# A change to a kernel

A Trainium2 kernel in raw Bass. Each change is traced through the code before it is run; then its result is given, and at the end why.

## The inputs

From the reference program:

~~~python
D_MODEL = 1024
BATCH = 1
SEQ = 2048
DEPTH = 1
MIX_WIDTH = D_MODEL
RET_WIDTH = MIX_WIDTH // 2
CONV_WIDTH = MIX_WIDTH - RET_WIDTH
RET_HEADS = 4
RET_HEAD_DIM = RET_WIDTH // RET_HEADS
CHUNK = 128
CONV_KERNEL = 31
MEM_LEN = 256
XATTN_HEADS = 4
XATTN_HEAD_DIM = D_MODEL // XATTN_HEADS
D_FF = 4 * D_MODEL
ROPE_THETA = 10000.0
EPS = 1e-6
IN_COLS = 4 * RET_WIDTH + 2 * CONV_WIDTH
kernel_name = "hybrid_retention_conformer_xattn_block"
_drawn_inputs = setup_inputs
def setup_inputs(seed: int = 0) -> dict:
    key = jax.random.key(seed)
    ks = jax.random.split(key, 24)
    f32 = jnp.float32
    def nrm(k, shape, scale):
        return jax.random.normal(k, shape, f32) * scale
    def gain(k, shape):
        return 1.0 + 0.05 * jax.random.normal(k, shape, f32)
    g0 = 1.0 - 2.0 ** (-5.0 - np.arange(RET_HEADS, dtype=np.float32))
    base_logit = jnp.asarray(np.log(g0) - np.log1p(-g0), f32)
    return {
        "x": jax.random.normal(ks[0], (BATCH, SEQ, D_MODEL), f32),
        "mem": jax.random.normal(ks[1], (BATCH, MEM_LEN, D_MODEL), f32),
        "positions": jnp.broadcast_to(jnp.arange(SEQ, dtype=jnp.int32), (BATCH, SEQ)),
        "mix_norm_w": gain(ks[2], (DEPTH, D_MODEL)),
        "w_in": nrm(ks[3], (DEPTH, D_MODEL, IN_COLS), D_MODEL ** -0.5),
        "ret_decay_f": base_logit[None] + 0.1 * jax.random.normal(ks[4], (DEPTH, RET_HEADS), f32),
        "ret_decay_b": base_logit[None] + 0.1 * jax.random.normal(ks[5], (DEPTH, RET_HEADS), f32),
        "ret_gn_w": gain(ks[6], (DEPTH, RET_WIDTH)),
        "ret_gn_b": nrm(ks[7], (DEPTH, RET_WIDTH), 0.02),
        "conv_w": nrm(ks[8], (DEPTH, CONV_KERNEL, 1, CONV_WIDTH), CONV_KERNEL ** -0.5),
        "conv_b": nrm(ks[9], (DEPTH, CONV_WIDTH), 0.02),
        "conv_ln_w": gain(ks[10], (DEPTH, CONV_WIDTH)),
        "conv_ln_b": nrm(ks[11], (DEPTH, CONV_WIDTH), 0.02),
        "w_out": nrm(ks[12], (DEPTH, MIX_WIDTH, D_MODEL), MIX_WIDTH ** -0.5),
        "xattn_norm_w": gain(ks[13], (DEPTH, D_MODEL)),
        "mem_norm_w": gain(ks[14], (DEPTH, D_MODEL)),
        "w_xq": nrm(ks[15], (DEPTH, D_MODEL, D_MODEL), D_MODEL ** -0.5),
        "w_xkv": nrm(ks[16], (DEPTH, D_MODEL, 2 * D_MODEL), D_MODEL ** -0.5),
        "w_xo": nrm(ks[17], (DEPTH, D_MODEL, D_MODEL), D_MODEL ** -0.5),
        "mlp_norm_w": gain(ks[18], (DEPTH, D_MODEL)),
        "w_ff1": nrm(ks[19], (DEPTH, D_MODEL, D_FF), D_MODEL ** -0.5),
        "w_ff2": nrm(ks[20], (DEPTH, D_FF, D_MODEL), D_FF ** -0.5),
        "final_norm_w": gain(ks[21], (D_MODEL,)),
    }
def setup_inputs(seed=0):
    import zlib
    import numpy as np
    out = dict(_drawn_inputs(seed))
    spreads = {}
    factors = {'ret_gn_w': 2.829,
     'ret_gn_b': 7.245,
     'conv_b': 3.812,
     'conv_ln_b': 6.903,
     'xattn_norm_w': 8.0,
     'mem_norm_w': 8.0,
     'mlp_norm_w': 6.601}
    for name, (base, spread) in spreads.items():
        noise = np.random.default_rng([zlib.crc32(name.encode()), seed]).standard_normal(out[name].shape)
        drawn = base * np.exp(spread * noise) if base else spread * noise
        out[name] = __import__('jax').numpy.asarray(drawn.astype(out[name].dtype))
    for name, factor in factors.items():
        out[name] = (out[name] * factor).astype(out[name].dtype)
    return out
~~~

## The kernel

This version passes the check below. Parts that the changes do not touch are left out, as marked.

~~~python
from contextlib import ExitStack
import numpy as np
import concourse.bass as bass
from concourse import mybir
F32 = mybir.dt.float32
F32R = mybir.dt.float32r
I32 = mybir.dt.int32
ALU = mybir.AluOpType
ACT = mybir.ActivationFunctionType
AX = mybir.AxisListType
P = 128
ROPE_THETA = 10000.0
# ... lines 13 to 15 left out
def build(nc, x, mem, positions, mix_norm_w, w_in, ret_decay_f, ret_decay_b, ret_gn_w, ret_gn_b,
          conv_w, conv_b, conv_ln_w, conv_ln_b, w_out, xattn_norm_w, mem_norm_w,
          w_xq, w_xkv, w_xo, mlp_norm_w, w_ff1, w_ff2, final_norm_w, rope_freq, out):
    S, D = x.shape[1], x.shape[2]
    M = mem.shape[1]
    KT = D // P
    NC = 512
    NS = S // NC
    HALF = S // 2
# ... lines 25 to 27 left out
    CT = CW // P
    TAPS = conv_w.shape[1]
    PAD = TAPS // 2
    HEADS = ret_decay_f.shape[1]
    HD = R // HEADS
    CH = S // P
    XH = 4
    XHD = D // XH
    FF = w_ff1.shape[2]
    FG = FF // D
    KSCALE = float(HD) ** -0.5
# ... lines 39 to 52 stand in the diff
    BP = len(SPLIT)
    PB = GP // 4
    G_HALF0 = HEADS * GP
    G_XO = NH * KT
    G_FF = G_XO + NH * KT
    G_PER_HALF = G_FF + FG * 2 * NH * KT
    J_HALF0 = HEADS * BP
# ... lines 60 to 66 left out
    proj_d = nc.dram_tensor("proj_d", [16, P, S], F32).ap()
    conv_d = nc.dram_tensor("conv_d", [CT, P, S], F32).ap()
    y_d = nc.dram_tensor("y_d", [KT, P, S], F32).ap()
    wqk_d = nc.dram_tensor("wqk_d", [XH, 2, P, KT, M], F32).ap()
    vwo_d = nc.dram_tensor("vwo_d", [2, KT, P, D], F32).ap()
    tab_d = nc.dram_tensor("tab_d", [2, P, S], F32).ap()
    es = ExitStack()
    with es:
        def sem(name):
            return es.enter_context(nc.semaphore(name))
        def alloc(stack, name, shape, dt):
            return stack.enter_context(nc.sbuf_tensor(name, shape, dt))
        ident = alloc(es, "ident", [P, P], F32)
        mean_mat = alloc(es, "mean_mat", [P, P], F32)
        sel = alloc(es, "sel", [P, P], F32)
        vec = alloc(es, "vec", [P, 60], F32)
        taps = alloc(es, "taps", [P, TAPS * CT], F32)
        cols = alloc(es, "cols", [P, 8], F32)
        eps, freq, half_pi, io_c = cols[:, 0:1], cols[:, 1:2], cols[:, 2:3], cols[:, 3:5]
        dec = alloc(es, "dec", [P, 2, HEADS], F32)
        lg = alloc(es, "lg", [P, 6, 2, HEADS], F32)
        zeta = alloc(es, "zeta", [P, 2, HEADS], F32)
        gch = alloc(es, "gch", [P, 2, HEADS], F32)
        junk = alloc(es, "junk", [P, 8], F32)
        mx, nb, sm, ri = (alloc(es, n, [P, 8], F32) for n in ("mx", "nb", "sm", "ri"))
        rt, rtx, nrt = (alloc(es, n, [P, 8], F32) for n in ("rt", "rtx", "nrt"))
        alloc(es, "to_4096", [P, 16], F32)
        with ExitStack() as over:
            wraw = alloc(over, "wraw", [P, 2, KT, P], F32)
        wrr = alloc(es, "wrr", [P, 2, KT, P], F32R)
        whi = alloc(es, "whi", [P, 2, KT, P], F32R)
        wlo = alloc(es, "wlo", [P, 2, KT, P], F32R)
        V_MIX, V_MEM, V_XN, V_MLP, V_FIN, V_CB, V_LNW, V_LNB, V_GNW, V_GNB = 0, 8, 16, 24, 32, 40, 44, 48, 52, 56
        ps = es.enter_context(nc.psum_tensor("ps", [P, 8, NC], F32))
        with ExitStack() as s1:
            xhi = alloc(s1, "xhi", [P, KT, NS, NC], F32R)
            xlo = alloc(s1, "xlo", [P, KT, NS, NC], F32R)
            mhi = alloc(s1, "mhi", [P, KT, M], F32R)
            mlo = alloc(s1, "mlo", [P, KT, M], F32R)
            with ExitStack() as s0:
                xt = alloc(s0, "xt", [P, 2, 4, D], F32)
                memt = alloc(s0, "memt", [P, 2, D], F32)
# ... lines 109 to 114 stand in the diff
            with ExitStack() as over:
                pos_i = alloc(over, "pos_i", [P, NC], I32)
# ... lines 117 to 124 stand in the diff
                return alloc(s2, name, list(shape), dt)
            qb_, qsb, vb, gb = (b2(n) for n in ("q_in", "q_sw", "v_in", "g_in"))
            q_rot_b, k_rot_b, q_f, q_b = (b2(n) for n in ("q_rot", "k_rot", "q_f", "q_b"))
            k_tok, v_tok, v_f, v_b = (b2(n, (P, CH, P)) for n in ("k_tok", "v_tok", "v_f", "v_b"))
            sT = b2("sT", (P, CH, P))
            io_t = sT[:, 0:3, :]
            y_b = b2("y_b", (P, NS, NC))
            st_f = b2("st_f", (P, CH, P))
            dmask = b2("dmask", (P, HEADS, P))
            xi_f, xi_b = b2("xi_f", (P, HEADS, P)), b2("xi_b", (P, HEADS, P))
            rec = b2("rec", (P, NC))
            st_b = b2("st_b", (P, CH, P))
            io_s = b2("io_s", (P, 2, P))
            cos_t, sin_t = b2("cos_t"), b2("sin_t")
            kb_, ksb = b2("k_in"), b2("k_sw")
            sg = b2("sg", (P, NS, NC))
            w1 = b2("w1", (P, 2, NC))
            cv = b2("cv", (P, CT, NC))
            cv_w = b2("cv_w", (P, 2, NC))
            cv_r = b2("cv_r", (P, NC))
        with ExitStack() as s3:
            def b3(name, shape, dt=F32, stack=s3):
                return alloc(stack, name, list(shape), dt)
            with ExitStack() as over:
                y_stage = b3("y_stage", (P, KT, NH, NC), F32, over)
            bhi, ahi, alo = (b3(n, (P, KT, NH, NC), F32R) for n in ("bhi", "ahi", "alo"))
            with ExitStack() as over:
                zfin = b3("zfin", (P, KT, NH, NC), F32, over)
            blo = b3("blo", (P, KT, NH, NC), F32R)
            res = b3("res", (P, KT, NH, NC))
            with ExitStack() as over:
                xs = b3("xs", (P, 2, 8, P), F32, over)
            wb = b3("wb", (P, 2, KT, P), F32R)
            rows = b3("rows", (P, 2, D))
            rstd = b3("rstd", (P, NH, NC))
            sq = b3("sq", (P, 2, NC))
            ssq = b3("ssq", (P, NH, NC))
            z = b3("z", (P, 2, NC))
            pr = sq[:, :, :].rearrange("p u (t m) -> p u t m", t=2)
            Y_ORDER = [4, 5, 6, 7, 0, 1, 2, 3]
            REGION = ((wrr, wb), (whi, wlo))
# ... lines 166 to 170 left out
        w_hi = sem("w_hi")
        w_ready = sem("w_ready")
        mm_done = sem("mm_done")
# ... lines 174 to 181 left out
        conv_step, acc_st = sem("conv_step"), sem("acc_st")
        st_st = [sem(f"st_st{n}") for n in range(NS)]
        kv_hi = sem("kv_hi")
        wt_hi, o_mm, m_mm = sem("wt_hi"), sem("o_mm"), sem("m_mm")
# ... lines 186 to 193 left out
        def wait_alone(eng, which, value):
            eng.wait_ge(which, value)
            eng.sem_inc(passed, 1)
# ... lines 197 to 206 left out
        tab_in, tab, tab_sin, tab_st = (sem(n) for n in ("tab_in", "tab", "tab_sin", "tab_st"))
        dec_in, iot, dec_dve, dec_act = (sem(n) for n in ("dec_in", "iot", "dec_dve", "dec_act"))
        l_tab, dpos, dlin, zero_st = sem("l_tab"), sem("dpos"), sem("dlin"), sem("zero_st")
# ... lines 210 to 212 left out
        v2 = sem("v2")
# ... lines 214 to 235 left out
        def _(sp):
            def load_weights(j, slot, src):
                sp.wait_ge(w_ready, j + 1)
                sp.dma_start(wraw[:, slot, :, :], src.rearrange("(k p) m -> p k m", p=P)).then_inc(w_full[slot], 16)
            def load_x(n):
                for t in range(4):
                    at = n * NC + t * P
                    sp.dma_start(xt[:, n % 2, t, :], x[0, at:at + P, :]).then_inc(x_in[n % 2][t], 16)
            load_x(0)
            def columns(slot, src):
                sp.dma_start(wraw[:, slot, :, :], src.rearrange("(k p) m -> p k m", p=P)).then_inc(w_full[slot], 16)
# ... lines 247 to 253 stand in the diff
                columns(1, w_xkv[0, :, bass.ds((KT + 2 * c) * P, P)])
            def proj_loads(c):
                split_of(c, "V0")
                columns(1, in_cols(c, "a"))
                split_of(c, "b")
                columns(0, w_xkv[0, :, bass.ds((KT + 2 * c + 1) * P, P)])
# ... lines 260 to 281 stand in the diff
            load_x(1)
            first_values(0)
            sp.dma_start(freq[:, :], rope_freq).then_inc(tab_in, 16)
            sp.dma_start(dec[:, 0, :], ret_decay_f[0:1, :].to_broadcast([P, HEADS])).then_inc(dec_in, 16)
            sp.dma_start(dec[:, 1, :], ret_decay_b[0:1, :].to_broadcast([P, HEADS])).then_inc(dec_in, 16)
            sp.wait_ge(xt_mm, KT)
# ... lines 288 to 291 left out
            with sp.Fori(1, HEADS) as c:
                sp.wait_ge(mm_done, GP * (c - 1) + GI["T1"] + 2)
                columns(0, in_cols(c, "b"))
                split_of(c - 1, "g")
# ... lines 296 to 298 left out
            def load_k(h):
                sp.dma_start(kb_[:, :], proj_d[4 + h]).then_inc(l_k, 16)
                sp.dma_start(ksb[0:H2, :], proj_d[4 + h, H2:P]).then_inc(l_ks, 16)
                sp.dma_start(ksb[H2:P, :], proj_d[4 + h, 0:H2]).then_inc(l_ks, 16)
# ... lines 303 to 307 left out
                sp.dma_start(qsb[H2:P, :], proj_d[h, 0:H2]).then_inc(l_qs, 16)
            def load_g(h):
                sp.dma_start(gb[:, :], proj_d[12 + h]).then_inc(l_g, 16)
            def load_conv(n):
                sp.dma_start(cv[:, :, :], conv_chunk(conv_d, n)).then_inc(c_in, 16)
            def conv_chunk(d, n):
# ... lines 314 to 327 stand in the diff
            load_g(0)
            for n in range(NS):
                sp.wait_ge(st_st[n], 1 + 16 * 4 * HEADS)
            leave_phase(sp)
            sp.wait_ge(phase, 5 * 1)
# ... lines 333 to 336 left out
            load_k(1)
# ... lines 338 to 341 left out
            for h in range(HEADS):
# ... lines 343 to 345 left out
                if h + 2 < HEADS:
                    sp.wait_ge(k_rot, h + 2)
                    load_k(h + 2)
# ... lines 349 to 361 left out
                sp.dma_start(y_d[h, :, n * NC:S], y_b[:, n:NS, :].rearrange("p a b -> p (a b)")).then_inc(y_st, 16)
# ... lines 363 to 370 left out
            for h in range(2):
# ... lines 372 to 394 left out
                sp.wait_ge(w_ready, J + KT + 2)
                sp.wait_ge(xr_mm, 16 * h + 16)
                load_keys(0)
                sp.wait_ge(mm_done, G + G_XO)
# ... lines 399 to 406 left out
                for i in range(2, KT // 2):
                    for s in range(2):
                        sp.wait_ge(mm_done, G + G_XO + 4 * (i - 2) + (4 if i == 2 else 2 * s + 2))
                        load_values(i, s)
                sp.wait_ge(mm_done, G + G_XO + 12)
                with sp.Fori(0, FG) as g:
                    with sp.Fori(0, KT // 2) as i:
                        for s in range(2):
                            load_weights(J + J_FF + 16 * g + 2 * i + s, s,
                                         w_ff1[0, :, bass.ds((KT * g + 2 * i + s) * P, P)])
                    with sp.Fori(0, KT // 2) as i:
                        for s in range(2):
                            load_weights(J + J_FF + 16 * g + KT + 2 * i + s, s,
                                         w_ff2[0, bass.ds(g * D, D), bass.ds((2 * i + s) * P, P)])
        @block.gpsimd
        def _(pool):
# ... lines 423 to 433 left out
            pool.memset(junk[:, 2:3], 0.0).then_inc(w_ready, 2)
            def split_weights(j, full, slot, used, which=mm_done):
                pool.wait_ge(w_full[slot], full)
                if used is not None:
                    wait_alone(pool, which, used)
                pool.tensor_scalar(whi[:, slot, :, :], wraw[:, slot, :, :], 1.0, 0.0, ALU.mult, ALU.add).then_inc(w_hi, 1)
                pool.wait_ge(w_hi, j + 1)
                pool.tensor_tensor(wlo[:, slot, :, :], wraw[:, slot, :, :], whi[:, slot, :, :],
                                   ALU.subtract).then_inc(w_ready, 1)
            def proj_split(c, name, used, which=mm_done):
                split_weights(BP * c + SPLIT[name], 16 * FILLS * c + 16 * NTH[name] + 16, SLOT[name], used, which)
            def done(c, item):
                return GP * c + GI[item] + 1
# ... lines 447 to 451 left out
            proj_split(0, "b", None)
            pool.wait_ge(x_rc, 2)
            pool.tensor_scalar(memt[:, 1, :], memt[:, 1, :], rx[:, 17:18], None, ALU.mult).then_inc(x_high, 1)
            scale_x(1, 3)
            proj_split(0, "V0", None)
            scale_x(2, 4)
            scale_x(3, 5)
            def proj_splits(c):
# ... lines 460 to 471 stand in the diff
                proj_split(c, "b", 1 + 2 * c, m_mm)
                proj_split(c, "V0", done(c - 1, "g3"))
                proj_splits(c)
            leave_phase(pool)
            def swapped_k(h):
                pool.wait_ge(l_ks, 32 * h + 32)
                pool.tensor_tensor(ksb[:, :], ksb[:, :], sin_t[:, :], ALU.mult).then_inc(p_ks, 1)
            def swapped_q(h):
                pool.wait_ge(l_qs, 32 * h + 32)
                pool.tensor_tensor(qsb[:, :], qsb[:, :], sin_t[:, :], ALU.mult).then_inc(p_qs, 1)
            def decayed_q(h):
                pool.wait_ge(q_rot, h + 1)
                if not isinstance(h, int) or h:
                    pool.wait_ge(y_mm, 4 * h)
                for dst, xi in ((q_f, xi_f), (q_b, xi_b)):
                    pool.tensor_tensor(dst[:, :].rearrange("p (c q) -> p c q", q=P),
                                       q_rot_b[:, :].rearrange("p (c q) -> p c q", q=P),
                                       xi[:, bass.ds(h, 1), :].to_broadcast([P, CH, P]), ALU.mult).then_inc(p_qf, 1)
# ... lines 490 to 493 left out
            def gated(h):
                for i in range(4):
                    pool.wait_ge(gate, 4 * h + i + 1)
                    pool.wait_ge(y_aff, 4 * h + i + 1)
                    dst = y_stage[:, HEADS - 1, i, :] if isinstance(h, int) and h == HEADS - 1 and i < NH else y_b[:, i, :]
# ... lines 499 to 503 left out
            pool.wait_ge(l_tab, 32)
            swapped_k(0)
            pool.wait_ge(mm_done, G_HALF0)
            pool.wait_ge(bank_free, G_HALF0 + G0)
# ... lines 508 to 518 left out
            pool.tensor_tensor(qsb[:, :], qsb[:, :], sin_t[:, :], ALU.mult).then_inc(p_qs, 1)
# ... lines 520 to 522 left out
            for s in range(2):
                split_weights(J_HALF0 + s, 16 * FILLS * HEADS + 16, s, G_HALF0)
# ... lines 525 to 557 left out
        def _(pe):
            def gemm(bank, slot, hi, lo, n, before=None, order=range(KT), block=None, whi=whi, wlo=wlo):
                o = ps[:, bank, 0:n]
                if block is not None:
                    pe.wait_ge(w_hi, block + 1)
                for k in order:
                    if before is not None:
                        before(k)
                    nc.tensor.matmul(o, whi[:, slot, k, :], hi(k), start=(k == order[0]), stop=False)
                    nc.tensor.matmul(o, whi[:, slot, k, :], lo(k), start=False, stop=False)
                if block is not None:
                    pe.wait_ge(w_ready, block + 3)
                for k in order:
                    last = nc.tensor.matmul(o, wlo[:, slot, k, :], hi(k), start=False, stop=(k == order[-1]))
                last.then_inc(mm_done, 1)
# ... lines 573 to 577 left out
            pe.transpose(ps[:, 5, 0:TAPS * CT], trow[0:TAPS * CT, :],
                         ident[0:TAPS * CT, 0:TAPS * CT]).then_inc(vec_mm, 1)
# ... lines 580 to 597 left out
            def flat(w, slot):
                return w[:, slot, :, :].rearrange("p k m -> p (k m)")
            def projections(c):
                def bank_taken(g):
                    if not isinstance(c, int) or g >= 4:
                        pe.wait_ge(proj_free[g % 4], PB * c + g // 4)
                def columns(name, n):
                    g = GI[f"{name}{n}"]
                    bank_taken(g)
                    gemm(g % 4, SLOT[name], lambda k: xhi[:, k, n, :], lambda k: xlo[:, k, n, :], NC,
                         block=BP * c + SPLIT[name] if n == 0 else None)
                def memory(name):
                    g = GI[name]
                    bank_taken(g)
                    gemm(g % 4, SLOT[name], lambda k: mhi[:, k, :], lambda k: mlo[:, k, :], M, block=BP * c + SPLIT[name])
# ... lines 613 to 629 stand in the diff
                    pe.wait_ge(w_full[slot], 16 * FILLS * c + 16 * NTH[f"Q{r}"] + 16)
                    for half in range(2):
                        bank_taken(g + half)
                        for k in range(4):
                            tr = pe.transpose(ps[:, (g + half) % 4, k * P:(k + 1) * P], wraw[:, slot, 4 * half + k, :], ident[:, :])
                        tr.then_inc(mm_done, 1)
                def keys_in(r):
                    slot, first, last = SLOT[f"Q{r}"], r == 0, r == 1
                    bank_left(pe, c, f"T{r}", 1)
                    bank_left(pe, c, f"K{r}")
                    kh, kl = khl[:, r, 0, :], khl[:, r, 1, :]
                    for k in range(KT):
                        if r == 0 and k % 2 == 0:
                            pe.wait_ge(pre_lo, 1 + 8 * c + k // 2 + 1)
                        high, low = (flat(w, slot)[:, k * P:(k + 1) * P] for w in (whi, wlo))
                        o = ps[:, 4 + k // 2, (k % 2) * M:(k % 2 + 1) * M]
                        nc.tensor.matmul(o, high, kh, start=first and k % 2 == 0, stop=False)
                        nc.tensor.matmul(o, high, kl, start=False, stop=False)
                        mm = nc.tensor.matmul(o, low, kh, start=False, stop=last and k % 2 == 1)
                    mm.then_inc(m_mm, 1)
                for item in ORDER:
                    kind, n = item[0], int(item[1])
                    if isinstance(c, int):
                        if item == "b0":
                            turn_x(0, 0, 2)
                            pe.wait_ge(xt_free, KT)
                        elif item == "b1":
# ... lines 657 to 664 left out
                    elif kind == "O":
# ... lines 666 to 670 left out
                    else:
                        columns(kind, n)
# ... lines 673 to 676 left out
            def key_tokens(h):
                pe.wait_ge(k_rot, h + 1)
                for i in range(4):
                    for c in range(4):
                        cc = 4 * i + c
                        last = pe.transpose(ps[:, 4 + i, c * P:(c + 1) * P], k_rot_b[:, cc * P:(cc + 1) * P], ident[:, :])
                    last.then_inc(kt_mm, 1)
            def value_tokens(h):
                pe.wait_ge(l_v, 16 * h + 16)
                for i in range(4):
                    pe.wait_ge(kt_ev, 4 * h + i + 1)
                    for c in range(4):
                        cc = 4 * i + c
                        last = pe.transpose(ps[:, 4 + i, c * P:(c + 1) * P], vb[:, cc * P:(cc + 1) * P], ident[:, :])
                    last.then_inc(vt_mm, 1)
            def core(h):
                pe.wait_ge(v2, 2 * h + 1)
# ... lines 694 to 696 left out
                for i in range(4):
                    for c in range(4):
                        cc = 4 * i + c
                        last = pe.matmul(ps[:, i, c * P:(c + 1) * P], k_tok[:, cc, :], v_f[:, cc, :], start=True, stop=True)
                    last.then_inc(kvf_mm, 1)
                pe.wait_ge(v2, 2 * h + 2)
                if not isinstance(h, int) or h:
                    pe.wait_ge(y_mul, 1 + 4 * h)
                for i in reversed(range(4)):
                    for c in range(4):
                        cc = 4 * i + c
                        last = pe.matmul(ps[:, 4 + i, c * P:(c + 1) * P], k_tok[:, cc, :], v_b[:, cc, :], start=True, stop=True)
                    last.then_inc(kvb_mm, 1)
                pe.wait_ge(q_rot, h + 1)
                pe.wait_ge(f_scan, 15 * h + 15)
                for i in range(4):
                    for c in range(4):
                        cc = 4 * i + c
                        last = pe.matmul(ps[:, i, c * P:(c + 1) * P], k_rot_b[:, cc * P:(cc + 1) * P],
                                         q_rot_b[:, cc * P:(cc + 1) * P], start=True, stop=True)
                    last.then_inc(s_mm, 1)
                pe.wait_ge(b_scan, 15 * h + 15)
                pe.wait_ge(p_qf, 2 * h + 2)
                for i in range(4):
                    pe.wait_ge(s_ev, 4 * h + i + 1)
                    for c in range(4):
# ... lines 723 to 726 left out
                        last = pe.matmul(o, st_b[:, cc, :], q_b[:, cc * P:(cc + 1) * P], start=False, stop=True)
                    last.then_inc(y_mm, 1)
# ... lines 729 to 731 left out
            def norms(h):
                pe.wait_ge(c_in, 16 * h + 16)
                pe.wait_ge(cen, 4 * h + 4)
                for c in range(CT):
                    last = pe.matmul(ps[:, 1, :], mean_mat[:, :], cv[:, c, :], start=(c == 0), stop=(c == CT - 1))
                last.then_inc(c_me, 1)
# ... lines 738 to 766 left out
            for h in range(2):
# ... lines 768 to 799 left out
                def scores(U):
                    hh, u = U // 4, U % 4
                    n = u // 2
                    high, low = (w[:, :, :, :].rearrange("p s k m -> p (s k m)") for w in REGION[hh % 2])
# ... lines 804 to 810 left out
                    for t in range(2):
                        o = ps[:, 4 + U % 2, t * M:(t + 1) * M]
                        tt = 2 * (u % 2) + t
                        for k in range(KT):
# ... lines 815 to 819 left out
                            last = pe.matmul(o, b, high[:, k * M:(k + 1) * M], start=False, stop=(k == KT - 1))
                    last.then_inc(sc_mm, 1)
                def turn_probs(U):
                    pe.wait_ge(p_nrm, 2 * (16 * h + U) + 2)
                    pe.wait_ge(pt_lo, 16 * h + U + 1)
                    for m in range(2):
                        for t in range(2):
                            last = pe.transpose(ps[:, 6 + U % 2, (2 * m + t) * P:(2 * m + t + 1) * P],
                                                pr[:, U % 2, t, m * P:(m + 1) * P], ident[:, :])
                    last.then_inc(pt_mm, 1)
                def token_sums():
                    pe.wait_ge(ss_done, 2 + Q_PER_HALF * h + 16)
                    pe.wait_ge(xr_cp, 16 * h + 16)
                    for n in range(NH):
                        for t in range(4):
                            last = pe.matmul(ps[:, 7, 4 * n + t:4 * n + t + 1], ssq[:, n, t * P:(t + 1) * P],
                                             mean_mat[:, 0:1], start=True, stop=True)
                    last.then_inc(n_mm, 2)
# ... lines 838 to 842 left out
                def out_product(i, idx):
# ... lines 844 to 847 left out
                    high, low = REGION[i % 2]
                    gemm(idx, s, lambda k: ahi[:, k, n, :], lambda k: alo[:, k, n, :], NC,
                         (lambda k: pe.wait_ge(pt_lo, 16 * h + 4 * (k // 2) + 4 + 2 * n)) if i == 0 and s == 0 else None,
                         whi=high, wlo=low)
# ... lines 852 to 881 left out
                for n in range(NH):
                    pe.wait_ge(zf, 16 * h + (16 if h == 0 else 8 * n + 8))
                    for t in range(4):
# ... lines 885 to 887 left out
                        for k in range(KT):
                            last = pe.transpose(ps[:, 4 + 2 * (t % 2) + k // 4, (k % 4) * P:(k % 4 + 1) * P],
                                                zfin[:, k, n, t * P:(t + 1) * P], ident[:, :])
                            if k % 4 == 3:
                                last.then_inc(f_tr, 1)
# ... lines 893 to 898 left out
        def _(act):
# ... lines 900 to 906 left out
            act.dma_start(trow[0:TAPS * CT, :], conv_w.rearrange("a t b (c p) -> (a t b c) p", p=P)).then_inc(vec_in, 16)
# ... lines 908 to 910 left out
            def square(src, to, done):
                if done >= 2:
                    act.wait_ge(x_sq, done - 1)
                act.activation(sqj[:, done % 2, :], src, ACT.Square, accum_out=ssx[:, to:to + 1]).then_inc(x_sq, 1)
# ... lines 915 to 918 left out
            def root(first, last, count):
                act.wait_ge(x_sq, count)
                act.activation(rx[:, first:last], ssx[:, first:last], ACT.Sqrt, bias=eps[:, :], scale=1.0 / D).then_inc(x_rt, 1)
# ... lines 922 to 947 left out
            with act.Fori(0, HEADS) as c:
                def evacuated(name, n):
                    g = GI[f"{name}{n}"]
                    act.wait_ge(mm_done, GP * c + g + 1)
                    return ps[:, g % 4, :], proj_free[g % 4]
                def store(name, tile, *chunks):
                    for n in chunks:
                        if name == "q":
                            bank_left(act, c, f"a{n}")
                        else:
                            act.wait_ge(st_st[n], 1 + 64 * c + 16 * "qkvg".index(name))
                        src, left = evacuated(name, n)
                        act.activation(st[:, n, :], src, ACT.Copy).then_inc(left, 1)
                        bank_left(act, c, f"{name}{n}")
                        act.dma_start(proj_d[tile + c, :, n * NC:(n + 1) * NC], st[:, n, :]).then_inc(st_st[n], 16)
                def gate(n):
                    act.wait_ge(st_st[n], 1 + 64 * c)
                    src, left = evacuated("b", n)
                    act.activation(st[:, n, :], src, ACT.Sigmoid).then_inc(left, 1)
                def high(name, dst):
                    g = GI[name]
                    act.wait_ge(mm_done, GP * c + g + 1)
                    act.activation(dst, ps[:, g % 4, 0:M], ACT.Copy).then_inc(kv_hi, 1)
                def query_high(r):
                    slot, g = SLOT[f"Q{r}"], GI[f"T{r}"]
                    for half in range(2):
                        act.wait_ge(mm_done, GP * c + g + half + 1)
                        act.activation(whi[:, slot, 4 * half:4 * half + 4, :].rearrange("p k m -> p (k m)"),
                                       ps[:, (g + half) % 4, :], ACT.Copy).then_inc(wt_hi, 1)
# ... lines 977 to 986 left out
                def made(first):
                    for m in range(first, first + 2):
                        made_high(m)
                    for m in range(first, first + 2):
                        made_store(m)
                act.wait_ge(tab_st, 1 + 32 * c)
                wait_alone(act, m_mm, 1 + 2 * c)
                act.dma_start(pos_i[:, :], positions[0:1, bass.ds(c * NC, NC)].to_broadcast([P, NC])).then_inc(tab_in, 16)
                gate(0)
                gate(1)
                wait_alone(act, o_mm, 1 + 2 * c)
                high("V0", vhl[:, 0, 0, :])
                gate(2)
                gate(3)
                act.wait_ge(tab, 9 * c + 9)
                act.activation(ang[:, :], ang[:, :], ACT.Sin).then_inc(tab_sin, 1)
                act.activation(turns[:, :], turns[:, :], ACT.Sin, bias=half_pi[:, :], scale=-1.0).then_inc(tab_sin, 1)
                act.wait_ge(tab_sin, 2 * c + 2)
# ... lines 1005 to 1034 stand in the diff
                for d, xi in ((0, xi_f), (1, xi_b)):
                    s = lg[:, 5, d, h:h + 1]
                    act.activation(xi[:, h, :], io_s[:, d, :], ACT.Exp, scale=s).then_inc(dec_act, 1)
                    act.activation(zeta[:, d, h:h + 1], io_c[:, d:d + 1], ACT.Exp, scale=s).then_inc(dec_act, 1)
            act.activation(gch[:, :, :], lg[:, 5], ACT.Exp, scale=float(P)).then_inc(dec_act, 1)
            def key_evac(h):
# ... lines 1041 to 1049 left out
            def weighted_values(h):
                act.wait_ge(vt_ev, 4 * h + 4)
                if not isinstance(h, int) or h:
                    wait_alone(act, kvb_mm, 4 * h)
                act.activation(v_f[:, :, :], v_tok[:, :, :], ACT.Copy, scale=zeta[:, 0, bass.ds(h, 1)]).then_inc(v2, 1)
                act.activation(v_b[:, :, :], v_tok[:, :, :], ACT.Copy, scale=zeta[:, 1, bass.ds(h, 1)]).then_inc(v2, 1)
            def affine(h):
                for i in range(4):
                    wait_alone(act, y_mul, 1 + 4 * h + i + 1)
                    act.activation(y_b[:, i, :], y_b[:, i, :], ACT.Identity, bias=vec[:, bass.ds(V_GNB + h, 1)],
                                   scale=vec[:, bass.ds(V_GNW + h, 1)]).then_inc(y_aff, 1)
# ... lines 1061 to 1069 left out
            def spreads(h):
                if not isinstance(h, int) or h:
# ... lines 1072 to 1138 left out
            for h in range(2):
                G = G_HALF0 + G_PER_HALF * h
                H = H_PER_HALF * h
                Q = Q_PER_HALF * h
                def residual(i, u, hb, qb, norm, order=S_FIRST, half=None):
                    for idx, (s, n) in enumerate(order):
# ... lines 1145 to 1149 left out
                        act.activation(bhi[:, 2 * i + s, n, :], res[:, 2 * i + s, n, :], ACT.Copy,
                                       scale=vec[:, bass.ds(norm + 2 * i + s, 1)]).then_inc(hi_done, 1)
# ... lines 1152 to 1191 left out
                if h == 0:
                    act.wait_ge(mm_done, G + G_FF + 32 * (FG - 1) + 16)
                    for k in Y_ORDER:
                        act.dma_start(y_stage[:, k, :, :].rearrange("p a b -> p (a b)"), y_d[k, :, HALF:S]).then_inc(y_in[k], 16)
# ... lines 1196 to 1202 left out
                if h == 0:
                    act.wait_ge(mm_done, G + G_PER_HALF)
# ... lines 1205 to 1222 left out
        def _(dve):
# ... lines 1224 to 1230 left out
            dve.tensor_copy(taps[:, :], ps[:, 5, 0:TAPS * CT]).then_inc(vec_ok, 1)
# ... lines 1232 to 1257 left out
            dve.memset(upad[:, 0:PAD], 0.0).then_inc(pad_ok, 1)
            dve.memset(upad[:, PAD + S:], 0.0).then_inc(pad_ok, 1)
# ... lines 1260 to 1273 left out
            with dve.Fori(0, HEADS) as c:
                def gated(n):
                    g = GI[f"a{n}"]
                    bank_left(dve, c, f"b{n}")
                    dve.wait_ge(mm_done, GP * c + g + 1)
                    dve.tensor_tensor(upad[:, PAD + n * NC:PAD + (n + 1) * NC], ps[:, g % 4, :], st[:, n, :],
                                      ALU.mult).then_inc(proj_free[g % 4], 1)
                def low(name, order, hl):
                    g = GI[name]
                    dve.wait_ge(kv_hi, 4 * c + order + 1)
                    dve.tensor_tensor(hl[:, 1, :], ps[:, g % 4, 0:M], hl[:, 0, :], ALU.subtract).then_inc(proj_free[g % 4], 1)
                def query_low(r):
                    slot, g = SLOT[f"Q{r}"], GI[f"T{r}"]
                    for half in range(2):
                        cut = slice(4 * half, 4 * half + 4)
                        dve.wait_ge(wt_hi, 4 * c + 2 * r + half + 1)
                        dve.tensor_tensor(wlo[:, slot, cut, :].rearrange("p k m -> p (k m)"), ps[:, (g + half) % 4, :],
                                          whi[:, slot, cut, :].rearrange("p k m -> p (k m)"), ALU.subtract).then_inc(proj_free[(g + half) % 4], 1)
                def made_low(m):
                    dve.wait_ge(pre_hi, 8 * c + m + 1)
                    dve.tensor_tensor(pst[:, m % 2, 1, :], ps[:, 4 + m % 4, :], pst[:, m % 2, 0, :], ALU.subtract).then_inc(pre_lo, 1)
                def tap(t):
                    src = upad[:, t:t + S]
                    dve.wait_ge(conv_step, 1 + TAPS * c + t)
                    if t == 0:
                        dve.wait_ge(acc_st, 1 + 16 * c)
                        ins = dve.tensor_scalar(acc[:, :], src, taps[:, bass.ds(c, 1)], vec[:, bass.ds(V_CB + c, 1)],
                                                ALU.mult, ALU.add)
                    else:
                        ins = dve.scalar_tensor_tensor(out=acc[:, :], in0=src, scalar=taps[:, bass.ds(CT * t + c, 1)],
                                                       in1=acc[:, :], op0=ALU.mult, op1=ALU.add)
                    ins.then_inc(conv_step, 1)
# ... lines 1306 to 1308 left out
                dve.wait_ge(conv_step, 1 + TAPS * c)
                low("V0", 0, vhl[:, 0])
# ... lines 1311 to 1321 left out
                gated(0)
                gated(1)
                low("V1", 1, vhl[:, 1])
                gated(2)
                gated(3)
                bank_left(dve, c, "a3")
# ... lines 1328 to 1346 stand in the diff
            dve.sem_inc(bank_free, G_HALF0 + G0)
            leave_phase(dve)
            def decay_masks():
                dve.wait_ge(iot, 5)
                dve.tensor_scalar(io_t[:, 1, :], io_t[:, 0, :], 0.0, None, ALU.max).then_inc(dpos, 1)
# ... lines 1352 to 1357 left out
                                                  in1=dmask[:, h, :], op0=ALU.mult, op1=ALU.add), 11 + h)
                dve.wait_ge(dec_act, 2 + 4 * HEADS + 1)
                step(dve.tensor_scalar(zeta[:, :, :], zeta[:, :, :], KSCALE, None, ALU.mult), 11 + HEADS)
            def rotate_k(h):
                dve.wait_ge(l_k, 16 * h + 16)
                dve.tensor_tensor(kb_[:, :], kb_[:, :], cos_t[:, :], ALU.mult).then_inc(r_k, 1)
                dve.wait_ge(r_k, h + 1)
                dve.wait_ge(p_ks, h + 1)
                dve.tensor_tensor(k_rot_b[:, :], kb_[:, :], ksb[:, :], ALU.add).then_inc(k_rot, 1)
            def rotate_q(h):
                dve.wait_ge(l_q, 16 * h + 16)
                dve.tensor_tensor(qb_[:, :], qb_[:, :], cos_t[:, :], ALU.mult).then_inc(r_q, 1)
                dve.wait_ge(r_q, h + 1)
                dve.wait_ge(p_qs, h + 1)
                dve.tensor_tensor(q_rot_b[:, :], qb_[:, :], qsb[:, :], ALU.add).then_inc(q_rot, 1)
            def scans(h):
                dve.wait_ge(y_mm, 4 * h)
                for c in range(CH - 1):
# ... lines 1376 to 1378 left out
                    dve.scalar_tensor_tensor(out=st_f[:, c + 1, :], in0=st_f[:, c, :], scalar=gch[:, 0, bass.ds(h, 1)],
                                             in1=ps[:, c // 4, (c % 4) * P:(c % 4 + 1) * P],
                                             op0=ALU.mult, op1=ALU.add).then_inc(f_scan, 1)
                for m in range(CH - 1):
# ... lines 1383 to 1386 left out
                    dve.scalar_tensor_tensor(out=st_b[:, c - 1, :], in0=st_b[:, c, :], scalar=gch[:, 1, bass.ds(h, 1)],
# ... lines 1388 to 1417 left out
            dve.wait_ge(l_tab, 32)
# ... lines 1419 to 1452 left out
            for h in range(2):
                G = G_HALF0 + G_PER_HALF * h
                H = H_PER_HALF * h
                Q = Q_PER_HALF * h
                def residual(i, g, hb, qb, norm, order=S_FIRST, half=None):
                    for idx, (s, n) in enumerate(order):
                        e = 4 * i + idx
                        m = 2 * i + s
                        dve.wait_ge(mm_done, g + e + 1)
# ... lines 1462 to 1523 left out
                def hidden(g):
                    with dve.Fori(0, KT // 2) as i:
                        for s in range(2):
                            for n in range(NH):
                                e = 4 * i + 2 * s + n
                                gg = G + G_FF + 32 * g + e
                                dve.wait_ge(mm_done, gg + 1)
# ... lines 1531 to 1537 left out
                def add_hidden(g, squares):
                    with dve.Fori(0, KT // 2) as i:
                        for s in range(2):
                            for n in range(NH):
# ... lines 1542 to 1544 left out
                                dve.wait_ge(mm_done, gg + 1)
# ... lines 1546 to 1596 left out
~~~

## The check

Each version is built for the chip and then run in the instruction-level simulator with its race detector on. The run must end, and the outputs must be finite and agree with the reference within bounds. A version can fail by a data race, a semaphore race, a deadlock, NaN or inf, wrong values, a read of memory that it has not written, or a refusal by the build. The simulator fills memory that was never written with NaN and refuses most reads of bytes that still belong to an earlier tile.

## Change 1, to the kernel above

~~~diff
--- before.py
+++ after.py
@@ -39,14 +39,14 @@
     XSCALE = float(XHD) ** -0.5
     assert HD == P and CT == HEADS == XH == NS == 4 and KT == 8 and NH == 2 and M == 2 * P and TAPS == 31
     COL = {"q": 0, "k": 4, "v": 8, "g": 12, "a": 16, "b": 20}
-    ORDER = ["b0", "b1", "V0", "b2", "b3", "a0", "a1", "V1", "a2", "a3", "q0", "q1", "K0", "q2", "q3",
-             "k0", "K1", "k1", "k2", "O0", "k3", "v0", "O1", "v1", "T0", "v2", "M0", "v3",
-             "g0", "T1", "g1", "M1", "g2", "g3"]
+    ORDER = ["b0", "b1", "V0", "b2", "b3", "a0", "a1", "V1", "a2", "a3", "q0", "q1", "O0", "q2", "q3",
+             "k0", "k1", "O1", "k2", "k3", "v0", "v1", "K0", "T0", "v2", "M0", "v3",
+             "g0", "g1", "K1", "T1", "g2", "M1", "g3"]
     GI, GP = {}, 0
     for item in ORDER:
         GI[item] = GP
         GP += {"O": 0, "M": 0, "T": 2}.get(item[0], 1)
-    SLOT = {"b": 0, "V0": 1, "a": 1, "V1": 0, "q": 0, "K0": 1, "k": 1, "K1": 0, "O0": 0, "v": 0, "O1": 1, "Q0": 1, "g": 1, "Q1": 0}
+    SLOT = {"b": 0, "V0": 1, "a": 1, "V1": 0, "q": 0, "O0": 1, "k": 1, "O1": 0, "v": 0, "K0": 1, "Q0": 1, "g": 1, "K1": 0, "Q1": 0}
     NTH = {name: [m for m in SLOT if SLOT[m] == s].index(name) for name, s in SLOT.items()}
     FILLS = 7
     SPLIT = {name: i for i, name in enumerate(m for m in SLOT if m[0] != "Q")}
@@ -109,6 +109,9 @@
                 vrow, trow = alloc(s0, "vrow", [P, P], F32), alloc(s0, "trow", [P, P], F32)
                 sqj = alloc(s0, "sqj", [P, 2, D], F32)
                 ssx, rx = alloc(s0, "ssx", [P, 18], F32), alloc(s0, "rx", [P, 18], F32)
+            upad = alloc(s1, "upad", [P, S + 2 * PAD + 2], F32)
+            acc = alloc(s1, "acc", [P, S], F32)
+            alloc(s1, "k_room", [P, 2528], F32)
             vhl = alloc(s1, "vhl", [P, 2, 2, M], F32R)
             with ExitStack() as over:
                 khl = alloc(over, "khl", [P, 2, 2, M], F32R)
@@ -117,8 +120,6 @@
             ang = alloc(s1, "ang", [P, NC], F32)
             turns = alloc(s1, "turns", [P, NC], F32)
             pst = alloc(s1, "pst", [P, 2, 2, NC], F32R)
-            upad = alloc(s1, "upad", [P, S + 2 * PAD + 2], F32)
-            acc = alloc(s1, "acc", [P, S], F32)
             st = alloc(s1, "st", [P, NS, NC], F32)
         with ExitStack() as s2:
             def b2(name, shape=(P, S), dt=F32):
@@ -247,7 +248,7 @@
             def rows_of(slot, src):
                 sp.dma_start(wraw[:, slot, :, :].rearrange("p k m -> p (k m)"), src).then_inc(w_full[slot], 16)
             def split_of(c, name):
-                sp.wait_ge(w_ready, BP * c + SPLIT[name] + 3)
+                wait_alone(sp, w_ready, BP * c + SPLIT[name] + 3)
             def in_cols(c, name):
                 return w_in[0, :, bass.ds((c + COL[name]) * P, P)]
             def first_values(c):
@@ -260,22 +261,22 @@
                 split_of(c, "V1")
                 columns(0, in_cols(c, "q"))
                 split_of(c, "a")
+                rows_of(1, w_xo[0, bass.ds(2 * c * P, P), :])
+                split_of(c, "O0")
+                columns(1, in_cols(c, "k"))
+                split_of(c, "q")
+                rows_of(0, w_xo[0, bass.ds((2 * c + 1) * P, P), :])
+                split_of(c, "O1")
+                columns(0, in_cols(c, "v"))
+                split_of(c, "k")
                 columns(1, w_xkv[0, :, bass.ds(2 * c * P, P)])
                 split_of(c, "K0")
-                columns(1, in_cols(c, "k"))
-                split_of(c, "q")
+                columns(1, w_xq[0, :, bass.ds(2 * c * P, P)])
+                split_of(c, "v")
                 columns(0, w_xkv[0, :, bass.ds((2 * c + 1) * P, P)])
-                split_of(c, "K1")
-                rows_of(0, w_xo[0, bass.ds(2 * c * P, P), :])
-                split_of(c, "O0")
-                columns(0, in_cols(c, "v"))
-                split_of(c, "k")
-                rows_of(1, w_xo[0, bass.ds((2 * c + 1) * P, P), :])
-                split_of(c, "O1")
-                columns(1, w_xq[0, :, bass.ds(2 * c * P, P)])
                 sp.wait_ge(mm_done, GP * c + GI["T0"] + 2)
                 columns(1, in_cols(c, "g"))
-                split_of(c, "v")
+                split_of(c, "K1")
                 columns(0, w_xq[0, :, bass.ds((2 * c + 1) * P, P)])
             columns(0, in_cols(0, "b"))
             sp.dma_start(memt[:, :, :], mem.rearrange("b (s p) d -> p (b s) d", p=P)).then_inc(mem_in, 16)
@@ -314,14 +315,16 @@
                 return d[:, :, n * NC:(n + 1) * NC].rearrange("c p n -> p c n")
             sp.wait_ge(tab_st, 1 + 32 * HEADS)
             sp.wait_ge(m_mm, 1 + 2 * HEADS)
+            sp.wait_ge(acc_st, 1 + 16 * HEADS)
+            sp.wait_ge(tab_st, 1 + 32 * HEADS)
+            for n in range(NS):
+                sp.wait_ge(st_st[n], 1 + 16 * 4)
+            sp.dma_start(sin_t[:, :], tab_d[0]).then_inc(l_tab, 16)
+            load_k(0)
+            sp.wait_ge(mm_done, GP * (HEADS - 1) + GI["K1"] + 1)
+            sp.dma_start(cos_t[:, :], tab_d[1]).then_inc(l_tab, 16)
             for s in range(2):
                 sp.wait_ge(pre_st[s], 1 + 16 * 4 * HEADS)
-            sp.wait_ge(acc_st, 1 + 16 * HEADS)
-            sp.dma_start(sin_t[:, :], tab_d[0]).then_inc(l_tab, 16)
-            sp.dma_start(cos_t[:, :], tab_d[1]).then_inc(l_tab, 16)
-            for n in range(NS):
-                sp.wait_ge(st_st[n], 1 + 16 * 4)
-            load_k(0)
             sp.wait_ge(mm_done, G_HALF0)
             load_v(0)
             load_q(0)
@@ -460,12 +463,12 @@
                 proj_split(c, "a", done(c, "V0"))
                 proj_split(c, "V1", done(c, "b3"))
                 proj_split(c, "q", done(c, "V1"))
-                proj_split(c, "K0", done(c, "a3"))
-                proj_split(c, "k", done(c, "K0"))
-                proj_split(c, "K1", done(c, "q3"))
-                proj_split(c, "O0", done(c, "K1"))
-                proj_split(c, "v", 1 + 2 * c + 1, o_mm)
-                proj_split(c, "O1", done(c, "k3"))
+                proj_split(c, "O0", done(c, "a3"))
+                proj_split(c, "k", 1 + 2 * c + 1, o_mm)
+                proj_split(c, "O1", done(c, "q3"))
+                proj_split(c, "v", 1 + 2 * c + 2, o_mm)
+                proj_split(c, "K0", done(c, "k3"))
+                proj_split(c, "K1", done(c, "v3"))
                 proj_split(c, "g", 1 + 2 * c + 1, m_mm)
             proj_splits(0)
             with pool.Fori(1, HEADS) as c:
@@ -613,17 +616,20 @@
                 def values_out(r):
                     slot, first, last = SLOT[f"O{r}"], r == 0, r == 1
                     bank_left(pe, c, f"V{r}")
-                    pe.wait_ge(w_ready, BP * c + SPLIT[f"O{r}"] + 3)
+                    pe.wait_ge(w_hi, BP * c + SPLIT[f"O{r}"] + 1)
                     if r == 0:
                         pe.wait_ge(pre_lo, 1 + 8 * c)
                     for m in range(2):
                         vh, vl = (vhl[:, r, part, m * P:(m + 1) * P] for part in range(2))
                         for o in range(2):
-                            bank = ps[:, 4 + 2 * m + o, :]
-                            high, low = (flat(w, slot)[:, o * NC:(o + 1) * NC] for w in (whi, wlo))
-                            nc.tensor.matmul(bank, vh, high, start=first, stop=False)
-                            nc.tensor.matmul(bank, vh, low, start=False, stop=False)
-                            mm = nc.tensor.matmul(bank, vl, high, start=False, stop=last)
+                            high = flat(whi, slot)[:, o * NC:(o + 1) * NC]
+                            nc.tensor.matmul(ps[:, 4 + 2 * m + o, :], vh, high, start=first, stop=False)
+                            nc.tensor.matmul(ps[:, 4 + 2 * m + o, :], vl, high, start=False, stop=False)
+                    pe.wait_ge(w_ready, BP * c + SPLIT[f"O{r}"] + 3)
+                    for m in range(2):
+                        for o in range(2):
+                            mm = nc.tensor.matmul(ps[:, 4 + 2 * m + o, :], vhl[:, r, 0, m * P:(m + 1) * P],
+                                                  flat(wlo, slot)[:, o * NC:(o + 1) * NC], start=False, stop=last)
                     mm.then_inc(o_mm, 1)
                 def query_rows(r):
                     slot, g = SLOT[f"Q{r}"], GI[f"T{r}"]
@@ -1005,30 +1011,28 @@
                 act.dma_start(tab_d[0, :, bass.ds(c * NC, NC)], ang[:, :]).then_inc(tab_st, 16)
                 act.dma_start(tab_d[1, :, bass.ds(c * NC, NC)], turns[:, :]).then_inc(tab_st, 16)
                 high("V1", vhl[:, 1, 0, :])
-                store("q", 0, 0, 1)
+                store("q", 0, 0, 1, 2, 3)
+                store("k", 4, 0, 1)
+                wait_alone(act, o_mm, 1 + 2 * c + 2)
+                made(0)
+                store("k", 4, 2)
+                made(2)
+                store("k", 4, 3)
+                store("v", 8, 0, 1)
                 wait_alone(act, tab_st, 1 + 32 * c + 32)
                 high("K0", khl[:, 0, 0, :])
-                store("q", 0, 2, 3)
-                store("k", 4, 0)
+                query_high(0)
+                store("v", 8, 2, 3)
+                store("g", 12, 0, 1)
                 high("K1", khl[:, 1, 0, :])
-                store("k", 4, 1, 2, 3)
-                store("v", 8, 0)
-                wait_alone(act, o_mm, 1 + 2 * c + 2)
-                made(0)
-                store("v", 8, 1)
-                query_high(0)
-                made(2)
-                store("v", 8, 2, 3)
-                store("g", 12, 0)
                 query_high(1)
-                store("g", 12, 1)
+                act.wait_ge(conv_step, 1 + TAPS * c + TAPS)
+                act.dma_start(conv_d[c], acc[:, :]).then_inc(acc_st, 16)
+                store("g", 12, 2)
                 wait_alone(act, m_mm, 1 + 2 * c + 2)
                 made(4)
-                store("g", 12, 2)
                 made(6)
                 store("g", 12, 3)
-                act.wait_ge(conv_step, 1 + TAPS * c + TAPS)
-                act.dma_start(conv_d[c], acc[:, :]).then_inc(acc_st, 16)
             leave_phase(act)
             act.wait_ge(iot, 5)
             for h in range(HEADS):
@@ -1328,19 +1332,17 @@
                 def taps_of(first, last):
                     for t in range(first, last):
                         tap(t)
-                taps_of(0, 5)
-                low("K0", 2, khl[:, 0])
-                taps_of(5, 11)
-                low("K1", 3, khl[:, 1])
-                taps_of(11, 22)
+                taps_of(0, 16)
                 made_low(0)
                 made_low(1)
-                tap(22)
+                taps_of(16, 18)
+                made_low(2)
+                made_low(3)
+                taps_of(18, 24)
+                low("K0", 2, khl[:, 0])
                 query_low(0)
-                made_low(2)
-                tap(23)
-                made_low(3)
                 taps_of(24, TAPS)
+                low("K1", 3, khl[:, 1])
                 query_low(1)
                 for m in range(4, 8):
                     made_low(m)
~~~

### Trace

1. The diff, hunk by hunk.
 - `ORDER`, `SLOT`: items are reordered; `GI`, `NTH` and `SPLIT` are derived from them.
 - Allocations: `upad` and `acc` move ahead of `vhl`, and `k_room` (2528 floats) is added.
 - SP `split_of`: uses `wait_alone`. `proj_loads`: new fill order for `wraw` slots 0 and 1.
 - SP phase change: `sin_t`, `load_k(0)` and `cos_t` load earlier, behind `acc_st`, `tab_st`, `st_st`, `mm_done`.
 - Pool `proj_splits`: order a, V1, q, O0, k, O1, v, K0, K1, g.
 - PE `values_out`: high products after `w_hi`, low products after `w_ready`; banks 4 to 7.
 - ACT: new evacuation order. DVE: new positions of `low`, `made_low`, `query_low` among the taps.

2. GI, recomputed. b0 0, b1 1, V0 2, b2 3, b3 4, a0 5, a1 6, V1 7, a2 8, a3 9, q0 10, q1 11, q2 12, q3 13, k0 14, k1 15, k2 16, k3 17, v0 18, v1 19, K0 20, T0 21 and 22, v2 23, v3 24, g0 25, g1 26, K1 27, T1 28 and 29, g2 30, g3 31. GP is 32, so `PB` stays 8 and every bank is released 8 times per trip. ACT drains q0 to q3, k0, k1, k2, k3, v0, v1, K0, T0, v2, v3, g0, g1, K1, T1, g2, g3: increasing g, so each release count meets the intended tile. g2 in bank 2 needs 8c+7, which are the releases of 2, 6, 10, 14, 18, 22 and 26. Nothing wrong with the banks.

3. Does `NTH` match the fills? Slot 0 in the dict: b, V1, q, O1, v, K1, Q1. SP fills slot 0 with b, V1 (odd `w_xkv` block), q, O1, v, K1, Q1. Slot 1 in the dict: V0, a, O0, k, K0, Q0, g; SP fills V0, a, O0, k, K0, Q0, g. Both have 7 entries, as `FILLS = 7` says. The `w_full` thresholds therefore fit.

4. Does `SPLIT` match the pool's split order? `SPLIT = {name: i for i, name in enumerate(m for m in SLOT if m[0] != "Q")}` goes by dict order, whose tail is `"v": 0, "K0": 1, "Q0": 1, "g": 1, "K1": 0, "Q1": 0`. The values are b 0, V0 1, a 2, V1 3, q 4, O0 5, k 6, O1 7, v 8, K0 9, g 10, K1 11; `BP` is 12.
 Pool issues b, V0, then a, V1, q, O0, k, O1, v, K0, K1, g. By position K1 is number 10 and g number 11. The two last numbers are swapped.
 In the old dict the tail is O0, v, O1, Q0, g, and the pool ended O0, v, O1, g, so the numbers agreed there.

5. What the swap does. `split_weights` does `pool.tensor_scalar(whi...).then_inc(w_hi, 1)`, then `pool.wait_ge(w_hi, j + 1)`, then the subtraction that increments `w_ready`.
 First trip, c = 0. For b, j = 0: `w_hi` is 1, wait 1, passes. For q, j = 4: `w_hi` 5, wait 5. For K0, j = 9: `w_hi` 10, wait 10. For K1, j = 11: its own `tensor_scalar` brings `w_hi` to 11, while the wait asks for 12. The twelfth increment belongs to g's split, which stands after this wait in the pool's own stream.
 Could another engine supply it? Every printed use of `w_hi` on PE is a wait; the one printed increment is in `split_weights`. An extra earlier increment in unseen lines would make all the other waits of `w_hi` one short of their producer, which the b count (wait 1 after one increment) does not suggest. Pool thus waits for an increment that only Pool can issue later.

6. Does the pool reach K1? K0's split waits `done(c, "k3")`, K1's `w_full[0]` for fill 5 (16 * 5 + 16 = 96) and `done(c, "v3")`, which is mm_done 25. SP loads K1 after `split_of(c, "v")`, w_ready >= 8 + 3 = 11: the initial 2 plus nine splits, b through v. That is met. PE reaches v3 through values_out(0), values_out(1), K0, T0 and M0.
 M0 needs `pre_lo` 1 to 4 above its base, from `made_low(0..3)`. These need ACT `made(0)` and `made(2)` behind `o_mm` 3, which O1 gives; and M0 also needs `low("K0")` and `query_low(0)` after tap 23. All of these run without K1. So Pool issues K1's high part and stops.

7. What stands behind it. PE after v3 meets g0: `block` is 10, so it waits `w_hi` >= 11. K1's high part already satisfies this, so high products could start on slot 1 of `whi`, which still holds the transposed Q0 weights; they were read in M0 after their writes were waited for, so no unordered access follows. Then `pe.wait_ge(w_ready, block + 3)` asks 13. `w_ready` is 2 + 10 = 12, since K1's subtraction never runs. PE stops there. ACT waits for g0's `mm_done`, SP for `split_of(c, "K1")`, w_ready 14. DVE finishes the taps and waits in `low("K1")` for `kv_hi`. Every engine is blocked.

8. Other places, briefly. `values_out`: the O0 high pass waits `w_hi` 6, which is O0's own increment; its low pass waits `w_ready` 8, being 2 + 6. Each of the four banks gets start only on its first r = 0 product and stop on its last r = 1 product, so with one group per bank the accumulation flags hold. The k split reuses slot 1 only after `o_mm` 2, v reuses slot 0 only after `o_mm` 3.

9. Space. In s1: xhi and xlo 131072, mhi and mlo 16384, upad 8320, acc 8192, k_room 10112, vhl 4096, ang and turns 4096 (khl and pos_i overlay these), pst 8192, st 8192: 198656 bytes per partition. The base tensors, with wrr, whi and wlo, are about 27.5 KB in both stages. s2 in the passing code is 199680 over the same base, larger by 1024 bytes, so s1 does not set a new peak. The build has room.

10. Early loads. s2 puts `cos_t` at 140288, `sin_t` at 148480, `kb_` at 156672 and `ksb` up to 173056. In s1 mlo ends at 147456, upad at 155776, acc at 163968, k_room at 174080. `sin_t` and the k loads fall on upad, acc and k_room, closed by the `acc_st` wait after all taps. `cos_t` also falls on mlo, and `sp.wait_ge(mm_done, GP * (HEADS - 1) + GI["K1"] + 1)` follows its last reader. These close.

11. Weighing. The swapped K1 and g numbers stop Pool in the first trip on every schedule: `w_hi` 11 against a wait of 12. The early g0 high products are a second result of the same swap, but never end in an output. The race detector has nothing unordered among the printed accesses before the stop. The forecast is a deadlock.

Verdict before the run: it deadlocks (chance of passing: 3 in 100).

### Result

The version deadlocked.

~~~text
DeadlockException: Deadlock detected!
simulate(): machine quiescent with 45 timeline(s) still parked — deadlock:
  core 0 I-109: parked on SemWait { wait: SyncWait { sync_type: semaphore, id: 109, ant_name: Some("w_ready"), wait_mode: sem_ge_imm, wait_value: Some(14), wait_reg: None }, receive_overhead_ns: 0 }
  core 0 I-11344: parked on SemWait { wait: SyncWait { sync_type: semaphore, id: 140, ant_name: Some("kv_hi"), wait_mode: sem_ge_reg, wait_value: None, wait_reg: Some("DVE_tmp_11341") }, receive_overhead_ns: 7 }
  core 0 I-2251: parked on SemWait { wait: SyncWait { sync_type: semaphore, id: 109, ant_name: Some("w_ready"), wait_mode: sem_ge_imm, wait_value: Some(13), wait_reg: None }, receive_overhead_ns: 29 }
[cut]
~~~

## Trying a fix

Steps 4, 5 and 7 found it: `w_ready` 14 is SP's `split_of(c, "K1")`, 13 is PE's `g0`, and the `kv_hi` wait is DVE's `low("K1")`; the rest is cut. `SLOT` must list `K1` before `g`, matching Pool's order and `SPLIT` everywhere.

~~~diff
--- before.py
+++ after.py
@@ -47,5 +47,5 @@
         GI[item] = GP
         GP += {"O": 0, "M": 0, "T": 2}.get(item[0], 1)
-    SLOT = {"b": 0, "V0": 1, "a": 1, "V1": 0, "q": 0, "O0": 1, "k": 1, "O1": 0, "v": 0, "K0": 1, "Q0": 1, "g": 1, "K1": 0, "Q1": 0}
+    SLOT = {"b": 0, "V0": 1, "a": 1, "V1": 0, "q": 0, "O0": 1, "k": 1, "O1": 0, "v": 0, "K0": 1, "Q0": 1, "K1": 0, "g": 1, "Q1": 0}
     NTH = {name: [m for m in SLOT if SLOT[m] == s].index(name) for name, s in SLOT.items()}
     FILLS = 7
~~~

`K1` becomes split 10 and `g` split 11. K1 then waits for its own `w_hi` 11, and its subtraction brings `w_ready` to 13, which `split_of(c, "K1")` asks for. `g0` waits for `w_hi` 12 and `w_ready` 14. Each slot keeps its order, so `NTH` and the `w_full` thresholds stand. The risk is a race that the deadlock hid, in later trips or in the early loads of `sin_t`, `cos_t` and `kb_`. Chance of passing: 85 in 100.

The patched version failed with a data race.

~~~text
RaceCondition: Single-core race (core 0)
WRITE(k_rot) without proper synchronization with prior op READ(xhi) which is PE instruction #3184, but this WRITE is only synchronized with PE instructions through #3162.
Prior Instruction I-3283 :  PE Matmult out=[dt.float32@ps_set+1536:[[4096, 128], [1, 512]]] in=[dt.float32r@xhi_set+11776:[[16384, 128], [1, 512]], dt.float32r@wlo_set+1664:[[2048, 128], [1, 128]]] start_tensor_calc=False stop_tensor_calc=False tile_size=(128, 128) tile_position=(0, 0) 
Current Instruction I-11374 : DVE TensorTensor wait:S[p_ks]>=1 out=[dt.float32@k_rot_set:[[2048, 128], [1, 2048]]] in=[dt.float32@k_in_set:[[2048, 128], [1, 2048]], dt.float32@k_sw_set:[[2048, 128], [1, 2048]]] op=AluOpType.add  update:S[k_rotd]++1
~~~

### A second try, on top of the first

The first fault is gone: the run gets past the projections, and a race that the deadlock hid now shows. `k_rot` occupies bytes 40960 to 49152 of `s2`, inside `xhi`. Element 11776 of `xhi` is k 5, n 3, and 1664 of `wlo` is slot 1, k 5: the low pass of `g3`. `rotate_k(0)` waits for `l_k`, `r_k` and `p_ks`, whose loads stand behind `acc_st`. ACT formerly issued the last `conv_d` store after `store("g", 12, 3)`, so `acc_st` covered `g3`; the change moved it before `store("g", 12, 2)`. The wait for `m_mm` covers M1 and what PE issued before it, but not `g3`. DVE must see `mm_done` at `G_HALF0` before writing `k_rot`. Moving the store or SP's loads back would undo the early start, so the wait goes before the add.

~~~diff
--- before.py
+++ after.py
@@ -1366,4 +1366,5 @@
                 dve.wait_ge(r_k, h + 1)
                 dve.wait_ge(p_ks, h + 1)
+                dve.wait_ge(mm_done, G_HALF0)
                 dve.tensor_tensor(k_rot_b[:, :], kb_[:, :], ksb[:, :], ALU.add).then_inc(k_rot, 1)
             def rotate_q(h):
~~~

`g3` brings `mm_done` to `G_HALF0`, and PE runs in order, so every read of `xhi` is finished before `k_rot` is written. PE needs nothing that DVE issues after this point to finish `g3`, so no cycle arises; later heads pass at once. Space is unchanged. `v_in`, `q_in` and `g_in` already load behind `G_HALF0`. The remaining risk is another write in left-out lines that leaned on the old `acc_st` order. Chance of passing: 81 in 100.

The patched version passed the check.

The run confirms that both faults are gone in the simulator; the patched version was not run on a chip. The patch cures them and keeps the early loads and the `cos_t` product. It gives up the overlap of `rotate_k(0)`'s add with `g3`, and whatever DVE issues after that wait is held with it; later heads repeat a wait already met. "DVE must see `mm_done` at `G_HALF0`" is too strong: an order passed on through another engine, as before the change, would also do.

## Why change 1 failed

The deciding rule comes from the code: where each item is waited for by its own number, the counts on one shared counter stand for their items only if the items raise the counter in the order of their numbers. A chip would stop too, because Pool waits for its own later increment.

The second fault has its own rule: a buffer laid over another may be written only once the last reader of the old bytes is ordered before the write, directly or through another engine. `m_mm` covers g2, which PE issues before M1, but not g3.

The trace in hindsight. Step 10 stops at the loads and misses a write behind them. `k_rot_b` lies on `xhi`, which g2 and g3 still read after K1. ACT now stores `acc` before g2, so the printed waits no longer hold `rotate_k(0)` behind g3; the second patch adds that wait. Steps 4 and 5 decided the deadlock, and step 7 named the values that the message then showed. The result settles step 5's doubt about an unseen extra increment. Step 8's one group per bank and the space sum of step 9 recount correctly. The second effect in step 7, g0's high products passing on K1's increment, is gone in the patched version, where g0 waits for the twelfth increment and that is g's own. Step 7's claim that the Q0 writes were waited for before M0 rests on `bank_left` in `keys_in`, whose body is left out.

To carry over. When work items are reordered and their semaphore numbers are derived from one table, compare the order of that table with the order in which the producing engine issues the items, entry by entry to the end. When a signal moves earlier, list every later access, write or read, that leaned on its old place.
